# A change to a kernel

A Trainium2 kernel in Tile. Each change is traced through the code before it is run; then its result is given, and at the end why.

## The inputs

From the reference program:

~~~python
D_MODEL = 1024
BATCH = 1
SEQ = 2048
DEPTH = 1
HEAD_DIM = 64
MIX_WIDTH = D_MODEL
FOX_HEADS = (MIX_WIDTH // 2) // HEAD_DIM
SWA_Q_HEADS = (MIX_WIDTH // 2) // HEAD_DIM
SWA_KV_HEADS = 2
SWA_GROUP = SWA_Q_HEADS // SWA_KV_HEADS
WINDOW = 128
Q_BLOCK = 128
ROPE_THETA = 10000.0
RMS_EPS = 1e-6
FOX_W = FOX_HEADS * HEAD_DIM
SWA_W = SWA_Q_HEADS * HEAD_DIM
SWA_KV_W = SWA_KV_HEADS * HEAD_DIM
IN_SIZES = (FOX_W, FOX_W, FOX_W, FOX_HEADS, FOX_W, SWA_W, SWA_KV_W, SWA_KV_W, SWA_W)
IN_WIDTH = FOX_W * 4 + FOX_HEADS + SWA_W * 2 + SWA_KV_W * 2
kernel_name = "hybrid_fox_swa_sink_parallel_heads"
_drawn_inputs = setup_inputs
def setup_inputs(seed: int = 0) -> dict:
    key = jax.random.key(seed)
    ks = jax.random.split(key, 12)
    x = jax.random.normal(ks[0], (BATCH, SEQ, D_MODEL), jnp.float32)
    c = jax.random.normal(ks[1], (BATCH, D_MODEL), jnp.float32)
    positions = jnp.broadcast_to(jnp.arange(SEQ, dtype=jnp.int32)[None, :], (BATCH, SEQ))
    w_ada = jax.random.normal(ks[2], (DEPTH, D_MODEL, 3 * D_MODEL), jnp.float32) * (0.5 * D_MODEL ** -0.5)
    b_ada = jax.random.normal(ks[3], (DEPTH, 3 * D_MODEL), jnp.float32) * 0.02
    g_pre = 1.0 + 0.1 * jax.random.normal(ks[4], (DEPTH, D_MODEL), jnp.float32)
    w_in = jax.random.normal(ks[5], (DEPTH, D_MODEL, IN_WIDTH), jnp.float32) * D_MODEL ** -0.5
    b_fgate = jax.random.uniform(ks[6], (DEPTH, FOX_HEADS), jnp.float32, 1.0, 4.0)
    sinks = jax.random.normal(ks[7], (DEPTH, SWA_Q_HEADS), jnp.float32)
    w_out = jax.random.normal(ks[8], (DEPTH, MIX_WIDTH, D_MODEL), jnp.float32) * MIX_WIDTH ** -0.5
    g_post = 1.0 + 0.1 * jax.random.normal(ks[9], (DEPTH, D_MODEL), jnp.float32)
    return {"x": x, "c": c, "positions": positions, "w_ada": w_ada, "b_ada": b_ada,
            "g_pre": g_pre, "w_in": w_in, "b_fgate": b_fgate, "sinks": sinks,
            "w_out": w_out, "g_post": g_post}
def setup_inputs(seed=0):
    import zlib
    import numpy as np
    out = dict(_drawn_inputs(seed))
    spreads = {}
    factors = {'sinks': 8.0}
    for name, (base, spread) in spreads.items():
        noise = np.random.default_rng([zlib.crc32(name.encode()), seed]).standard_normal(out[name].shape)
        drawn = base * np.exp(spread * noise) if base else spread * noise
        out[name] = __import__('jax').numpy.asarray(drawn.astype(out[name].dtype))
    for name, factor in factors.items():
        out[name] = (out[name] * factor).astype(out[name].dtype)
    return out
~~~

## The kernel

This version passes the check below. Parts that the changes do not touch are left out, as marked.

~~~python
import math
from contextlib import ExitStack
import concourse.bass as bass
import concourse.tile as tile
from concourse import mybir
from concourse.bass_isa import ReduceOp
from concourse.masks import make_identity
from concourse._compat import with_exitstack
F32 = mybir.dt.float32
F16 = mybir.dt.float16
BF16 = mybir.dt.bfloat16
I32 = mybir.dt.int32
# ... lines 13 to 15 left out
P = 128
S = 2048
D = 1024
KT = D // P
NB = S // P
CH = 512
NCH = S // CH
# ... lines 23 to 26 left out
VB = P + 8
# ... lines 28 to 35 left out
def hybrid_layer(
    ctx: ExitStack,
# ... lines 38 to 51 left out
):
    nc = tc.nc
    V, A, G, PE, SP = nc.vector, nc.scalar, nc.gpsimd, nc.tensor, nc.sync
    xs, os_ = x[0], out[0]
    w_ada0, w_in0, w_out0 = w_ada[0], w_in[0], w_out[0]
    DRAM = bass.MemoryType.DRAM
    PSUM = bass.MemoryType.PSUM
    dram = ctx.enter_context(tc.tile_pool(name="dram", bufs=1, space=DRAM))
    bkx = ExitStack()
    ps_bk = bkx.enter_context(tc.tile_pool(name="ps_bk", bufs=1, space=PSUM, reuse_waits="tile"))
    psx = ExitStack()
    ps_x = psx.enter_context(tc.tile_pool(name="ps_x", bufs=5, space=PSUM, reuse_waits="tile"))
    const = ctx.enter_context(tc.tile_pool(name="const", bufs=1))
    small = ctx.enter_context(tc.tile_pool(name="small", bufs=4))
    o_d = [dram.tile([CH, D], F32, name=f"o_d{t}") for t in range(NCH)]
    z_d = dram.tile([KT, P, S], F32, name="z_d")
# ... lines 68 to 74 left out
    def rsqrt_mean(dst, ss, n):
        v = sm(n, "rs_v")
        V.tensor_scalar(v[:], ss, 1.0 / D, EPS, op0=ALU.mult, op1=ALU.add)
        y = sm(n, "rs_y")
        h = small.tile([P, n], I32, tag="rs_h", name="rs_h")
        V.tensor_scalar(h[:], v[:].bitcast(I32), 1, None, op0=ALU.logical_shift_right)
        V.tensor_scalar(y[:].bitcast(I32), h[:], -1, 0x5F3759DF, op0=ALU.mult, op1=ALU.add)
        V.tensor_scalar(v[:], v[:], -0.5, None, op0=ALU.mult)
        for it in range(3):
            t = sm(n, "rs_t")
            if n == 1:
                V.scalar_tensor_tensor(t[:], y[:], y[:], v[:], op0=ALU.mult, op1=ALU.mult)
            else:
                V.tensor_tensor(t[:], y[:], y[:], op=ALU.mult)
                V.tensor_tensor(t[:], t[:], v[:], op=ALU.mult)
            y2 = dst if it == 2 else sm(n, "rs_y")
            V.scalar_tensor_tensor(y2[:], t[:], 1.5, y[:], op0=ALU.add, op1=ALU.mult)
            y = y2
    def root_scale(dst, ss):
        h = small.tile([P, 1], I32, tag="rs_h", name="sc_h")
# ... lines 95 to 100 stand in the diff
    wpq = right.enter_context(tc.tile_pool(name="wpq", bufs=1, side="right"))
    mxp = right.enter_context(tc.tile_pool(name="mxp", bufs=3, side="right"))
    early = ExitStack()
    def early_pool(name, bufs):
        return early.enter_context(tc.tile_pool(name=name, bufs=bufs, side="right", reuse_waits="tile"))
    xin, hst, vbw = early_pool("xin", 4), early_pool("hst", 3), early_pool("vbw", 1)
# ... lines 107 to 113 stand in the diff
    wmx = const.tile([P, 32], F32, name="wmx")
    wmt = [const.tile([P, 32], F32, name=f"wmt{n}") for n in range(2)]
    V.memset(wmx[:], 0.0)
    Gp = const.tile([P, KT], F32, name="Gp")
    Shp = const.tile([P, KT], F32, name="Shp")
    ident = const.tile([P, P], F32, name="ident")
    identh = const.tile([P, P], F16, name="identh")
    lift = const.tile([P, 1], F32, name="lift")
    pfl = const.tile([P, 1], F32, name="pfl")
    csum = const.tile([P, 8, NB], F32, name="csum")
    dmask = const.tile([P, P], BF16, name="dmask")
    triu = const.tile([P, P], F32, name="triu")
    ones = const.tile([P, P], F32, name="ones")
    sil = const.tile([P, KT], F32, name="sil")
# ... lines 128 to 134 left out
    wsc = const.tile([P, KT], F32, name="wsc")
# ... lines 136 to 141 left out
    held, order_ = set(), [0, 1, 2]
# ... lines 143 to 155 left out
    def after(n, f):
        late.append([n, f])
# ... lines 158 to 165 left out
    def w_load(key, pieces, eng=None):
        width = VB if key == "vb" else P
        raw = (vbw if key == "vb" else wpool).tile([P, KT, width], F32, tag="wraw", name=f"wr_{key}")
        o = 0
        for col0, n in pieces:
            (eng or G).dma_start(raw[:, :, o:o + n], w_in0[:, col0:col0 + n].rearrange("(k p) n -> p k n", p=P))
            o += n
        wq[key] = [raw]
    def w_max(key):
# ... lines 175 to 178 left out
        def put():
            G.dma_start(md[:].rearrange("(b j) o -> b (j o)", b=4),
                    mt[:].rearrange("(b r) j -> b r j", b=4)[:, 0, :])
            wq[key].append(md)
        if lag[0]:
            after(lag[0], put)
        else:
            put()
    def w_back(key):
        mxr = mxp.tile([P, P], F32, tag="mxr", name="mxr")
        G.dma_start(mxr[:], wq[key].pop().rearrange("p o -> (p o)").partition_broadcast(P))
        wq[key].append(mxr)
    def w_scale(key):
        floor = key[:2] == "qk"
        raw, mxr = wq[key]
        if key in first:
# ... lines 195 to 205 left out
        wq[key] = [raw, pw, sw]
    def w_high(key):
        raw, pw, sw = wq[key]
        width = VB if key == "vb" else P
        pool = vbw if key == "vb" else wpq if key[0] in "qk" else wpool
        whl = pool.tile([P, 2, KT, width], F16, tag="whl", name=f"wh_{key}")
        A.activation(whl[:, 0], raw[:], AF.Identity, scale=sw[:])
        wq[key].append(whl)
    def w_low(key, part, parts=2):
        raw, pw, sw, whl = wq[key]
        ks = slice(KT * part // parts, KT * (part + 1) // parts)
        V.scalar_tensor_tensor(whl[:, 1, ks], raw[:, ks], sw[:], whl[:, 0, ks], op0=ALU.mult, op1=ALU.subtract)
        if part == parts - 1:
# ... lines 219 to 225 left out
    scl, isc, czs, kaps = {}, {}, {}, {}
    def col(name):
        return const.tile([P, 1], F32, name=name)
    def w_done(key):
        kind, j = key[:2], key[2:]
        pw = pws[key]
        if kind == "qk":
# ... lines 233 to 243 left out
        else:
            czs[key] = col(f"cz_{key}")
            V.tensor_scalar(czs[key][:], pw[:], pH[:], 2.0 ** -29, op0=ALU.mult, op1=ALU.mult)
            n = int(j) + (4 if kind == "zb" else 0)
            V.tensor_tensor(fac8[:, n:n + 1], kaps["vb" if kind == "zb" else f"va{j}"][:], czs[key][:], op=ALU.mult)
    def pieces(key):
# ... lines 250 to 252 left out
        if kind == "qk":
            return [(OFF_QA + j * 64, 64), (OFF_KA + j * 64, 64)]
        return [({"qb": OFF_QB, "kb": OFF_KB, "va": OFF_VA, "za": OFF_ZA, "zb": OFF_ZB}[kind] + j * P, P)]
    def proj_units(key, ci, evac):
        st_ = {}
        def unit(k):
            if k == 0:
                st_[0] = bank(True)
            whl, ps = wq[key], bk[st_[0]][:]
            for n, (a, b) in enumerate(((0, 0), (0, 1), (1, 0))):
                PE.matmul(ps, whl[:, a, k, :], hT[ci][:, b, k, :],
                          start=(k == 0 and n == 0), stop=(k == KT - 1 and n == 2))
            if k == KT - 1:
                evac(ps, lambda: release(st_[0]))
        return [lambda k=k: unit(k) for k in range(KT)]
    def value_units(key, ci, dst):
        st_ = {}
        def unit(n_):
            if n_ == 0:
                st_[0] = bank(True)
            whl, ps = wq[key], bk[st_[0]][:]
            u = n_ // 2
            for k in range(4 * (n_ % 2), 4 * (n_ % 2) + 4):
                for n, (a, b) in enumerate(((0, 0), (1, 0), (0, 1))):
                    PE.matmul(ps[:, u * P:(u + 1) * P], hT[ci][:, a, k, u * P:(u + 1) * P], whl[:, b, k, :],
                              start=(k == 0 and n == 0), stop=(k == KT - 1 and n == 2))
            if n_ == 7:
                hi, lo = dst()
                pv4 = ps.rearrange("p (t h d) -> p t h d", t=4, h=2)
                after(1, lambda: A.activation(hi, pv4, AF.Copy, scale=PS_SCALE))
                def low():
                    for h in range(2):
                        V.scalar_tensor_tensor(lo[:, :, h], pv4[:, :, h], PS_SCALE, hi[:, :, h],
                                               op0=ALU.mult, op1=ALU.subtract)
                    release(st_[0])
                after(2, low)
# ... lines 289 to 295 stand in the diff
                if lag[0]:
                    after(lag[0], store)
                else:
                    store()
            def store():
                G.dma_start(z_d[kt, :, ci * CH:(ci + 1) * CH], t[:])
# ... lines 302 to 308 stand in the diff
        else:
            xt[t] = (xlate["pool"] if t >= 12 else xin).tile([P, D], F32, tag="xt", name=f"xt{t}")[:]
        SP.dma_start(xt[t], xs[t * P:(t + 1) * P, :])
    def squares(ci, us=range(4)):
        if ci not in rstd:
            rstd[ci] = sm(4, "ss"), sm(4, "rst")
        for u in us:
            junk = hst.tile([P, D], BF16, tag="junk", name="junk", bufs=1)
            A.activation(junk[:], xt[ci * 4 + u], AF.Square, accum_out=rstd[ci][0][:, u:u + 1])
    def root(ci):
        ss, rst = rstd[ci]
        rsqrt_mean(rst, ss[:], 4)
    def normal(ci, us=range(4)):
        for u in us:
            t, r = ci * 4 + u, rstd[ci][1][:, u:u + 1]
            if ci == 0 or (ci == 1 and u % 2):
                A.activation(xt[t], xt[t], AF.Copy, scale=r)
            else:
                V.tensor_scalar(xt[t], xt[t], r, None, op0=ALU.mult)
    def turn(ci, k):
        px = ps_x.tile([P, CH], F32, tag="x", name="px")
        for u in range(4):
            PE.transpose(px[:, u * P:(u + 1) * P], xt[ci * 4 + u][:, k * P:(k + 1) * P], ident[:])
        hf = hst.tile([P, CH], F32, tag="hf", name="hf")
        hi, lo = hT[ci][:, 0, k, :], hT[ci][:, 1, k, :]
        high = k % 2 == 0 if ci else k in (0, 4)
        def scaled():
            for dst in ([hi] if high else []) + [hf[:]]:
                A.activation(dst, px[:], AF.Identity, scale=Gp[:, k:k + 1], bias=Shp[:, k:k + 1])
        def split():
            if not high:
                V.tensor_copy(hi, hf[:])
            V.tensor_tensor(lo, hf[:], hi, op=ALU.subtract)
        return scaled, split
    def turn_x(ci, k):
        scaled, split = turn(ci, k)
        after(1, scaled)
        after(2, split)
    def spread(g):
        gr, gc = slice(32 * g, 32 * g + 32), slice(g * CH, (g + 1) * CH)
        for r in range(4):
            rr = slice(32 * r, 32 * r + 32)
            SP.dma_start(cosT[rr, gc], cs_[gr, :])
            SP.dma_start(sinT[rr, gc], (sp_ if r % 2 else sn_)[gr, :])
    start = ExitStack()
    st = start.enter_context(tc.tile_pool(name="start", bufs=1, reuse_waits="tile"))
    wad = start.enter_context(tc.tile_pool(name="wad", bufs=8, reuse_waits="tile"))
    with tc.manual_schedule():
        rows = st.tile([P, P], F32, name="rows")
        posi = st.tile([P, CH], I32, name="posi")
        ifr = st.tile([P, 1], F32, name="ifr")
        A.dma_start(ifr[:], inv_freq)
        for g in range(4):
            A.dma_start(posi[32 * g:32 * g + 32, :], positions[0, g * CH:(g + 1) * CH].partition_broadcast(32))
# ... lines 363 to 365 left out
        SP.dma_start(rows[0:8], c[0].rearrange("(k p) -> k p", p=P))
        SP.dma_start(rows[8:16], g_pre[0].rearrange("(k p) -> k p", p=P))
        SP.dma_start(rows[16:40], b_ada[0].rearrange("(k p) -> k p", p=P))
        wa = {}
        def load_ada(half, k):
            wa[half, k] = wad.tile([P, D], F32, tag="wa", name=f"wa{half}{k}")
            SP.dma_start(wa[half, k][:], w_ada0[k * P:(k + 1) * P, half * D:(half + 1) * D])
# ... lines 373 to 375 left out
        for key in first[:2]:
            w_load(key, pieces(key))
        G.dma_start(snk[:], sinks[0].partition_broadcast(P))
        G.dma_start(bfg[:], b_fgate[0].partition_broadcast(P))
        V.tensor_copy(identh[:], ident[:])
        PE.transpose(bk[0][:, :P], rows[:], ident[:])
        cols = st.tile([P, 40], F32, name="cols")
        V.tensor_copy(cols[:], bk[0][:, :40])
        th = st.tile([P, KT], F32, name="th")
        A.activation(th[:], cols[:, 0:8], AF.Tanh, scale=0.5)
        hc = st.tile([P, KT], F32, name="hc")
        V.tensor_scalar(hc[:], cols[:, 0:8], 0.5, None, op0=ALU.mult)
        V.scalar_tensor_tensor(sil[:], th[:], 1.0, hc[:], op0=ALU.add, op1=ALU.mult)
        silb = st.tile([P, KT, 32], F32, name="silb")
        V.tensor_copy(silb[:], sil[:].unsqueeze(2).broadcast_to([P, KT, 32]))
        sel = st.tile([P, P], F32, name="sel")
# ... lines 392 to 395 left out
        arow = [st.tile([P, D], F32, name=f"arow{n}") for n in range(2)]
# ... lines 397 to 402 left out
        def ada_row(half, n):
            A.activation(arow[half][:, n * CH:(n + 1) * CH], pm[half][n][:], AF.Copy)
# ... lines 405 to 412 left out
        zero = st.tile([P, 2 * P], F32, name="zero")
        V.memset(zero[:], 0.0)
        bm1 = st.tile([P, 2 * P], F32, name="bm1")
        G.affine_select(bm1[:], zero[:], [[-1, 2 * P]], ALU.is_ge, NEG, base=P, channel_multiplier=1)
        G.affine_select(bmask[:], bm1[:], [[1, 2 * P]], ALU.is_ge, NEG, base=-1, channel_multiplier=-1)
        dm32 = st.tile([P, P], F32, name="dm32")
        G.affine_select(dm32[:], zero[:, :P], [[-1, P]], ALU.is_ge, NEG, base=0, channel_multiplier=1)
        G.affine_select(triu[:], ones[:], [[1, P]], ALU.is_ge, 0.0, base=0, channel_multiplier=-1)
        ang = st.tile([P, CH], F32, name="ang")
        kh = st.tile([P, CH], F32, name="kh")
        kl = st.tile([P, CH], F32, name="kl")
# ... lines 424 to 430 left out
        V.tensor_tensor(kl[:], kl[:], kh[:], op=ALU.subtract)
        rest, parts = TWO_PI, []
        for _ in range(3):
            e = math.floor(math.log2(rest))
            q = 2.0 ** (e - 11)
            part = math.floor(rest / q) * q
            parts.append(part)
            rest -= part
        for part in parts:
            for kk in (kh, kl):
                V.scalar_tensor_tensor(ang[:], kk[:], -part, ang[:], op0=ALU.mult, op1=ALU.add)
# ... lines 442 to 446 left out
        A.activation(sp_[:], ang[:], AF.Sin)
        V.scalar_tensor_tensor(kh[:], ang[:], -1.0, ang[:], op0=ALU.mult, op1=ALU.max)
        V.tensor_scalar(kh[:], kh[:], -1.0, math.pi / 2, op0=ALU.mult, op1=ALU.add)
        A.activation(cs_[:], kh[:], AF.Sin)
        A.activation(sn_[:], sp_[:], AF.Copy, scale=-1.0)
        A.activation(dmask[:], dm32[:], AF.Copy)
        def col8(name):
            return st.tile([P, KT], F32, name=name)
# ... lines 455 to 458 left out
        w_load("zb0", pieces("zb0"), SP)
        for t in range(4, 8):
            load_x(t)
        w_load("zb1", pieces("zb1"), SP)
        for k in range(0, KT, 2):
            ada_two(1, k)
        mx3 = st.tile([P, 3], F32, name="mx3")
        for n, key in enumerate(first[:2]):
            V.tensor_reduce(mx3[:, n:n + 1], wq[key][0][:], axis=AX.XY, op=ALU.max, apply_absolute_value=True)
        def over_all(cols_, dst, name):
            n = cols_.shape[1]
            PE.transpose(bk[0][0:n, 0:P], cols_, ident[:])
            m = st.tile([n, 1], F32, name=f"m{name}")
            V.tensor_reduce(m[:], bk[0][0:n, 0:P], axis=AX.X, op=ALU.max)
            d = st.tile([n, n], F32, name=f"d{name}")
# ... lines 474 to 477 left out
        for n, key in enumerate(first[:2]):
# ... lines 479 to 494 left out
        pre = st.tile([P, 1], F32, name="pre")
# ... lines 496 to 505 left out
        rm = st.tile([P, 2], F32, name="rm")
# ... lines 507 to 509 left out
        rmx = st.tile([P, 1], F32, name="rmx")
# ... lines 511 to 518 left out
        bm = st.tile([P, 1], F32, name="bm")
# ... lines 520 to 522 left out
        ipH = st.tile([P, 1], F32, name="ipH")
# ... lines 524 to 542 left out
        for key in ("kb", "vb"):
# ... lines 544 to 547 left out
    def open_fox():
# ... lines 549 to 552 left out
        fxv = right.enter_context(tc.tile_pool(name="fxv", bufs=1, side="right", reuse_waits="tile"))
        vt = fx["vt"] = fxv.tile([P, NB, 8, VW], F16, name="vt")
        fx["lk"] = fxv.tile([P, 3, NB], F16, name="lk")
        fx["lq"] = [fxv.tile([P, 2, 4], F16, name=f"lq{n}") for n in range(2)]
        fx["cst"] = cst = fxv.tile([P, 2, XR], F16, name="cst")
# ... lines 558 to 565 left out
    def swa_pool(name, bufs, **kw):
        return swa.enter_context(tc.tile_pool(name=name, bufs=bufs, reuse_waits="tile", **kw))
    op_ = swa_pool("op", 3)
    onp = swa_pool("onp", 2)
    stp = swa_pool("stp", 2)
# ... lines 571 to 574 left out
    xlate["pool"] = xlx.enter_context(tc.tile_pool(name="xlate", bufs=4, reuse_waits="tile"))
    fl = fap.tile([P, NB, 8], F32, name="fl")
    kst = [kvp.tile([P, 2, S], F16, name=f"kst{g}") for g in range(2)]
    vb = kvp.tile([P, NB, 2, P], F16, name="vb")
    turn_lag = [0]
    def evac_rope(ci, finish, pool):
        cols_ = slice(ci * CH, (ci + 1) * CH)
        def evac(ps, free):
            qf = swt.tile([P, CH], F32, tag="qf", name="qf")
            qs = swt.tile([P, CH], F32, tag="qs", name="qs")
            qc = op_.tile([P, CH], F32, tag="tz", name="qc")
            stg = (pool or abp).tile([P, 2, CH], F16, tag="st", name="stb")
            def copy():
                A.activation(qf[:], ps, AF.Copy, scale=PS_SCALE)
                for r in range(4):
                    SP.dma_start(qs[32 * r:32 * r + 32, :], qf[32 * (r ^ 1):32 * (r ^ 1) + 32, :])
            def cos():
                V.scalar_tensor_tensor(qc[:], ps, PS_SCALE, cosT[:, cols_], op0=ALU.mult, op1=ALU.mult)
                free()
            def low():
                V.tensor_tensor(stg[:, 1, :], qc[:], stg[:, 0, :], op=ALU.subtract)
                finish(stg)
            after(1, copy)
            after(2, cos)
            d = turn_lag[0]
            after(5 + d, lambda: G.tensor_tensor(qs[:], qs[:], sinT[:, cols_], op=ALU.mult))
            after(6 + d, lambda: V.tensor_tensor(qc[:], qc[:], qs[:], op=ALU.add))
            after(7 + d, lambda: A.activation(stg[:, 0, :], qc[:], AF.Copy))
            after(8 + d, low)
        return evac
    def kb_units(ci):
        cols_ = slice(ci * CH, (ci + 1) * CH)
        def finish(stg):
            for g in range(2):
                for h in range(2):
                    SP.dma_start(kst[g][64 * h:64 * h + 64, :, cols_], stg[64 * g:64 * g + 64, :, :])
        return proj_units("kb", ci, evac_rope(ci, finish, stp))
    def vb_units(ci):
        st_ = {}
        def unit(n_):
# ... lines 615 to 618 left out
            ps = bk[st_[u // 2]][:, o:o + VB]
            for k in range(4 * (n_ % 2), 4 * (n_ % 2) + 4):
                for n, (a, b) in enumerate(((0, 0), (1, 0), (0, 1))):
                    PE.matmul(ps, hT[ci][:, a, k, u * P:(u + 1) * P], whl[:, b, k, :],
                              start=(k == 0 and n == 0), stop=(k == KT - 1 and n == 2))
            if n_ % 4 == 3:
                t0, n = 4 * ci + 2 * (u // 2), st_[u // 2]
                ps2 = bk[n][:, 0:2 * VB].rearrange("p (t c) -> p t c", t=2)
                def high():
                    for h in range(2):
                        A.activation(vb[:, t0:t0 + 2, h, 0:64], ps2[:, :, 64 * h:64 * h + 64], AF.Copy, scale=PS_SCALE)
                def low():
                    for h in range(2):
                        V.scalar_tensor_tensor(vb[:, t0:t0 + 2, h, 64:128], ps2[:, :, 64 * h:64 * h + 64], PS_SCALE,
                                               vb[:, t0:t0 + 2, h, 0:64], op0=ALU.mult, op1=ALU.subtract)
# ... lines 634 to 636 left out
                after(1, high)
                after(2, low)
        return [lambda n=n: unit(n) for n in range(8)]
    def gates():
# ... lines 641 to 644 left out
        def logs():
            A.activation(na, na, AF.Exp)
            A.activation(na, na, AF.Ln, bias=1.0)
# ... lines 648 to 670 left out
        after(1, logs)
        after(3, total)
        after(4, sums)
# ... lines 674 to 678 left out
    class Pair:
# ... lines 680 to 694 left out
        def maxima(self):
            key = f"qb{self.j}"
            snk2 = snk[:, 2 * self.j:2 * self.j + 2]
            self.sm_ = sws.tile([P, 2, 2, 2 * P + 1], F32, tag="ss", name="sm_")
            m = sm(4, "b_m")
            self.nb = sm(4, "b_nb")
            for e, (i, k0, nk) in enumerate(self.blocks):
                w = nk * P
                G.tensor_copy(self.sm_[:, e, :, w:w + 1], snk2.unsqueeze(2))
                for h in range(2):
                    V.tensor_tensor_reduce(self.sm_[:, e, h, :w], self.pss[:, h, e * 2 * P:e * 2 * P + w],
                                           bmask[:, 2 * P - w:], scale=scl[key][:], scalar=snk2[:, h:h + 1],
                                           op0=ALU.add, op1=ALU.max, accum_out=m[:, 2 * e + h:2 * e + h + 1])
                V.tensor_scalar(self.nb[:, 2 * e:2 * e + 2], m[:, 2 * e:2 * e + 2], -1.0, LIFT,
                                op0=ALU.mult, op1=ALU.add)
        def exps(self):
            self.rs = sm(4, "b_rs")
            for e, (i, k0, nk) in enumerate(self.blocks):
                for h in range(2):
                    p, c = self.sm_[:, e, h, :nk * P + 1], slice(2 * e + h, 2 * e + h + 1)
                    A.activation(p, p, AF.Exp, bias=self.nb[:, c], accum_out=self.rs[:, c])
        def split(self):
            n = self.nt * P
            m = 8 * self.j + self.i // 2
            part = [ring[(2 * m + a) % 3] for a in range(2)]
            self.ptt = ptp.tile([P, 2, 8, P], F16, tag="pt", name="ptb")
# ... lines 721 to 724 left out
            cuts = [(p, [t[:, at * P:at * P + k * p.shape[2]].rearrange("p (k c) -> p k c", k=k) for t in part])
                    for p, at, k in cuts]
            def high():
                for p, (hi, lo) in cuts:
                    A.activation(hi, p, AF.Copy)
                SP.dma_start_transpose(self.ptt[:, 0, 0:self.nt, :], part[0][:, 0:n])
            def low():
                for p, (hi, lo) in cuts:
                    V.tensor_tensor(lo, p, hi, op=ALU.subtract)
                SP.dma_start_transpose(self.ptt[:, 1, 0:self.nt, :], part[1][:, 0:n])
                self.rinv = sm(4, "b_ri")
                V.reciprocal(self.rinv[:], self.rs[:])
            after(1, high)
            after(2, low)
        def pv(self):
# ... lines 740 to 748 left out
            def out_():
                on = onp.tile([P, 2, P], F32, tag="on", name="on")
                V.tensor_tensor(on[:].rearrange("p e (h d) -> p (e h) d", h=2), po[:],
                                self.rinv[:].unsqueeze(2).broadcast_to([P, 4, 64]), op=ALU.mult)
                G.dma_start(o_d[i // 4][(i % 4) * P:(i % 4 + 2) * P, (4 + j) * P:(5 + j) * P]
                            .rearrange("(e p) c -> p e c", p=P), on[:])
            after(1, out_)
    pkeys, punits = [], []
    def add(key, us):
        if key not in pkeys and key not in ("kb", "vb"):
            at = len(punits) - (24 if key[:2] == "za" else 0)
            leads = (46, 36, 26, 15, 11, 8, 7, 5) if key[:2] in ("va", "zb") else (46, 36, 26, 14, 9, 6, 4, 3)
            fs = (lambda: w_load(key, pieces(key)), lambda: w_max(key), lambda: w_back(key), lambda: w_scale(key),
                  lambda: w_high(key), lambda: w_low(key, 0), lambda: w_low(key, 1), lambda: w_done(key))
            for n, f in enumerate(fs):
                if key == "zb0":
                    if n >= 3:
                        events.setdefault(n + 9, []).append(f)
                elif key == "zb1":
                    if n >= 3:
                        events.setdefault((18, 20, 22, 24, 25)[n - 3], []).append(f)
                else:
                    events.setdefault(max(at - leads[n], n), []).append(f)
        if key not in pkeys:
            pkeys.append(key)
        punits.extend(us)
    events = {}
    others = []
    for kind, j in (("zb", 0), ("zb", 1), ("va", 0), ("zb", 2), ("zb", 3), ("va", 1), ("va", 2)):
        key = f"{kind}{j}"
        others += [(key, va_units(j, ci) if kind == "va" else proj_units(key, ci, evac_z(4 + j, key, ci)))
                   for ci in range(NCH)]
# ... lines 781 to 797 left out
    for ci in range(NCH):
        n0 = len(punits)
        add("kb", kb_units(ci))
        add("vb", vb_units(ci))
        if ci < 3:
            add(*others[ci])
            add(*others[NCH + ci])
            mine, punits[n0:] = punits[n0:], []
            at_ = [14, 16, 18, 20, 22, 24, 26, 28] if ci else [17, 19, 21, 23, 25, 27, 29, 31]
            for n, u in enumerate(mine):
                punits.append(u)
                if n in at_:
                    punits.append(lambda ci=ci, k=at_.index(n): turn_x(ci + 1, k))
# ... lines 811 to 818 left out
    n0 = len(punits)
# ... lines 820 to 822 left out
    add(*others[NCH - 1])
    add("qb0", qb_units(0, 1))
    add(*others[2 * NCH - 1])
    N_PRO = len(punits)
    qbs = [(f"qb{c_ // 4}", qb_units(c_ // 4, c_ % 4)) for c_ in range(2, 16)]
    n_o = 2 * NCH
    for n, (key, us) in enumerate(qbs):
        add(key, us)
        lim = 2 * NCH + n + 1 if n + 1 < len(qbs) else len(others)
# ... lines 832 to 834 left out
    N_SWA = len(punits)
    for ci in range(2):
        add("va3", va_units(3, ci))
    def evac_qk(hd, ci):
        cols_ = slice(ci * CH, (ci + 1) * CH)
        def evac(ps, free):
            T = Ts[hd % 2]
            stg = stp.tile([P, 2, CH], F16, tag="st", name="stq")
            def lo():
                V.scalar_tensor_tensor(stg[:, 1, :], ps, PS_SCALE, stg[:, 0, :], op0=ALU.mult, op1=ALU.subtract)
                free()
                for n in range(2):
                    SP.dma_start(T[0:64, n, cols_], stg[0:64, 0, :])
                SP.dma_start(T[64:128, 3, cols_], stg[64:128, 0, :])
                SP.dma_start(T[0:64, 2:4, cols_], stg[64:128, :, :])
                SP.dma_start(T[64:128, 1, cols_], stg[0:64, 1, :])
            after(1, lambda: A.activation(stg[:, 0, :], ps, AF.Copy, scale=PS_SCALE))
            after(2, lo)
        return evac
    def qk_units(hd, ci):
        return proj_units(f"qk{hd}", ci, evac_qk(hd, ci))
    def za_units(hd, n):
        j, ci = hd // 2, 2 * (hd % 2) + n
        return proj_units(f"za{j}", ci, evac_z(j, f"za{j}", ci))
    for ci in range(NCH):
        add("qk0", qk_units(0, ci))
    N_QK0 = len(punits)
    for ci in range(2, NCH):
        add("va3", va_units(3, ci))
# ... lines 864 to 873 stand in the diff
        for _ in range(n):
            for f in events.pop(pos[0], []):
                f()
            punits[pos[0]]()
            pos[0] += 1
            if each:
                each()
    cnt = [0]
    def tick2():
        cnt[0] += 1
        if cnt[0] % 2 == 0:
            tick()
    swa_order = tc.manual_schedule()
    with swa_order:
# ... lines 888 to 894 left out
        ring = [(stp if n < 2 else spp).tile([P, 2, CH], F16, tag="st", name=f"sp{n}")[:]
# ... lines 896 to 904 left out
        for n, wd in enumerate(windows):
            goal = base + (N_SWA - base) * (n + 1) // NW
            todo = goal - pos[0]
            part = [todo * (m + 1) // 4 - todo * m // 4 for m in range(4)]
# ... lines 909 to 911 left out
            fill(part[0])
            tick()
            fill(part[1])
# ... lines 915 to 920 left out
            fill(part[2])
            tick()
            fill(part[3])
# ... lines 924 to 938 left out
    def fox_pool(name, bufs, **kw):
        return fox.enter_context(tc.tile_pool(name=name, bufs=bufs, reuse_waits="tile", **kw))
# ... lines 941 to 945 left out
    foxl, foxo = ExitStack(), ExitStack()
    op_ = foxl.enter_context(tc.tile_pool(name="opa", bufs=2, reuse_waits="tile"))
    stp = foxl.enter_context(tc.tile_pool(name="stpa", bufs=3, reuse_waits="tile"))
    fxq = fox_pool("fxq", 1, side="right")
    gat = fox_pool("gat", 1, side="right")
# ... lines 951 to 954 left out
    def w_square(m):
        if m:
            t = wsq.pop(m - 1)[:]
            A.activation(t, t, AF.Square, accum_out=wss[:, m - 1:m])
        if m < 32:
            wsq[m] = wsp.tile([P, 2 * P], F32, tag="wsq", name="wsq")
            SP.dma_start(wsq[m][:], w_out0[m // 4 * P:(m // 4 + 1) * P, m % 4 * 2 * P:(m % 4 + 1) * 2 * P])
# ... lines 962 to 967 left out
    cmask = gat.tile([P, CH], BF16, name="cmask")
    fxs = ExitStack()
    fxp = fxs.enter_context(tc.tile_pool(name="fxp", bufs=3, side="right", reuse_waits="tile"))
    fxh = fxs.enter_context(tc.tile_pool(name="fxh", bufs=3, side="right", reuse_waits="tile"))
    gacc = gat.tile([P, D], F32, name="gacc")
    gw = {}
    def gate_load(k):
        gw[k] = gat.tile([P, D], F32, tag="gw", name=f"gw{k}")
        src = {KT: b_ada[0, 2 * D:3 * D].partition_broadcast(P), KT + 1: g_post[0].partition_broadcast(P)}
        G.dma_start(gw[k][:], src[k] if k in src else w_ada0[k * P:(k + 1) * P, 2 * D:3 * D])
    def gate_use(k):
        if k == 0:
            V.tensor_scalar(gacc[:], gw[k][:], sil[:, 0:1], None, op0=ALU.mult)
        elif k < KT:
            V.scalar_tensor_tensor(gacc[:], gw[k][:], sil[:, k:k + 1], gacc[:], op0=ALU.mult, op1=ALU.add)
        elif k == KT:
            for n in range(2):
                cc = slice(n * CH, (n + 1) * CH)
                pg = bk[bank()][:]
                PE.matmul(pg, ones[:], gacc[:, cc], start=True, stop=True)
                V.tensor_tensor(gw[k][:, cc], pg, gw[k][:, cc], op=ALU.add)
            V.tensor_copy(gacc[:], gw[k][:])
        else:
            V.tensor_tensor(gacc[:], gacc[:], gw[k][:], op=ALU.mult)
    def const_rows(n, slot):
        px = bk[bank()][:]
        PE.matmul(px[0:XR, 0:P], fx["cst"][:, slot // 2, :], identh[:], start=True, stop=True)
        for c_ in range(NCH):
            after(1, lambda c_=c_: A.activation(
                Ts[n][64:XR, slot, c_ * CH:(c_ + 1) * CH].rearrange("p (u q) -> p u q", u=4),
                px[64:XR, 0:P].unsqueeze(1).broadcast_to([XR - 64, 4, P]), AF.Copy))
    def ext_rows(cols, w, places):
        px = bk[bank()][:]
        PE.matmul(px[0:w, 0:P], cols, identh[:], start=True, stop=True)
        rw = fxr.tile([48, P], F16, tag="rw", name="rw")
        def put():
            A.activation(rw[0:w, :], px[0:w, 0:P], AF.Copy)
            for c0, n, dst in places:
                SP.dma_start(dst, rw[c0:c0 + n, :])
        after(1, put)
    vt, lk, lq = fx["vt"], fx["lk"], fx["lq"]
    Ts = [fxq.tile([P, 4, S], F16, name=f"T{n}") for n in range(2)]
    def key_limbs(hd):
        cv = sm(NB, "a_cv")
        V.tensor_scalar(cv[:], csum[:, hd, :], isc[f"qk{hd}"][:], None, op0=ALU.mult)
# ... lines 1013 to 1023 left out
    def max_units(hd, ci):
        T = Ts[hd % 2]
        def seg(u, pc):
# ... lines 1027 to 1036 left out
            else:
                V.tensor_tensor_reduce(mx[:, :w], mx[:, :w], cmask[:, CH - w:], scale=1.0, scalar=2 * NEG,
                                       op0=ALU.add, op1=ALU.max, accum_out=m3[:, u, pc:pc + 1])
# ... lines 1040 to 1058 left out
    class Step:
# ... lines 1060 to 1067 left out
        def scores(self):
            T, ci = Ts[self.hd % 2], self.ci
            self.st = ps_st.tile([P, 2 * CH], F32, tag="st", name="sta")
            for b, u0, o in self.blocks:
# ... lines 1072 to 1075 left out
                PE.matmul(self.st[:, o:o + w], T[:, 3, kb_], T[:, 1, qc], start=True, stop=False)
                PE.matmul(self.st[:, o:o + w], T[0:XR, 2, kb_], T[0:XR, 0, qc], start=False, stop=True)
        def exp32(self):
            self.p32 = fxp.tile([P, 2 * CH], F32, tag="p32", name="p32")
            A.activation(self.p32[:, :self.w], self.st[:, :self.w], AF.Exp, scale=scl[f"qk{self.hd}"][:], bias=lift[:])
            if self.blocks[0][0] >= 4 * self.ci:
                n = self.blocks[1][2]
                pd = self.p32[:, :2 * n].rearrange("p (b q) -> p b q", b=2)[:, :, :P]
                G.affine_select(pd, pd, [[0, 2], [1, P]], ALU.is_ge, 0.0, base=0, channel_multiplier=-1)
        def high(self):
            self.ph = fxh.tile([P, 2, 2 * CH], F16, tag="ph", name="pha")
            A.activation(self.ph[:, 0, :self.w], self.p32[:, :self.w], AF.Copy)
        def low(self):
            V.tensor_tensor(self.ph[:, 1, :self.w], self.p32[:, :self.w], self.ph[:, 0, :self.w], op=ALU.subtract)
        def pv(self):
# ... lines 1091 to 1102 left out
            if self.last:
                rinv = sm(4, "a_ri")
                V.reciprocal(rinv[:], po[:, :, 64])
                on = op_.tile([P, 4, 64], F32, tag="ona", name="ona")
                V.tensor_tensor(on[:], po[:, :, 0:64], rinv[:].unsqueeze(2).broadcast_to([P, 4, 64]), op=ALU.mult)
                SP.dma_start(o_d[self.ci][:, hd * 64:(hd + 1) * 64].rearrange("(u p) d -> p u d", p=P), on[:])
        po_ = {}
    steps = []
    for hd in range(8):
        for ci in range(NCH):
            bl = [[b, b + 1] for b in range(0, 4 * ci + 4, 2)]
            steps += [Step(hd, ci, b, n == 0, n == len(bl) - 1) for n, b in enumerate(bl)]
    NS = len(steps) // 8
    munits, ext = [], None
    for hd in range(8):
        for ci in range(NCH):
            us, ext2 = max_units(hd, ci)
# ... lines 1120 to 1126 stand in the diff
        nonlocal op_, stp
        foxl.close()
# ... lines 1129 to 1138 stand in the diff
        V.reciprocal(fm[:], fm[:])
        V.tensor_tensor(ysc[:], wrt[:], fm[:], op=ALU.mult)
        V.tensor_scalar(wsc[:], fac8[:], ysc[:], None, op0=ALU.mult)
    w_raw = {}
    def w_out_load(m):
        k, cc = m % KT, slice((m // KT) * CH, (m // KT + 1) * CH)
        w_raw[m] = stp.tile([P, CH], F32, tag="st", name=f"wo{m}")
        SP.dma_start(w_raw[m][:], w_out0[k * P:(k + 1) * P, cc])
    def w_out_split(m):
        k, cc = m % KT, slice((m // KT) * CH, (m // KT + 1) * CH)
# ... lines 1149 to 1155 stand in the diff
        def load(self):
            t = self.t
            rows_ = slice(t * P, (t + 1) * P)
            self.o = Ts[0][:, t % 2, :].bitcast(F32)
            SP.dma_start(self.o, o_d[t // 4][(t % 4) * P:(t % 4 + 1) * P, :])
            self.z = Ts[0][:, 2 + t % 2, :].bitcast(F32).rearrange("p (k n) -> p k n", k=KT)
            SP.dma_start(self.z, z_d[:, :, rows_].rearrange("k p n -> p k n"))
        def turn(self, lag):
            px = [bk[bank()][:].rearrange("p (k n) -> p k n", k=4) for _ in range(2)]
            for k in range(KT):
                PE.transpose(px[k // 4][:, k % 4, :], self.o[:, k * P:(k + 1) * P], ident[:])
            self.hl = wpool.tile([P, 2, KT, P], F16, tag=("whl", "wraw")[self.t % 2], name="oz")
            self.sc = sm(1, "w_pw")
            hi, lo = self.hl[:, 0], self.hl[:, 1]
            gs = sm(1, "w_mx")
            def gate():
                for h in range(2):
                    z = self.z[:, 4 * h:4 * h + 4, :]
                    V.tensor_tensor(z, px[h], z, op=ALU.mult)
            def squares_():
                junk = stp.tile([P, KT, P], BF16, tag="st", name="zj")
                A.activation(junk[:], self.z, AF.Square, accum_out=gs[:])
            def scale_():
                pg = bk[bank()][:, 0:1]
                PE.matmul(pg, ones[:], gs[:], start=True, stop=True)
                root_scale(self.sc[:], pg)
            after(1, gate)
            after(2, squares_)
            after(lag, scale_)
            after(lag + 1, lambda: A.activation(hi, self.z, AF.Copy, scale=self.sc[:]))
            after(lag + 2, lambda: V.scalar_tensor_tensor(lo, self.z, self.sc[:], hi, op0=ALU.mult, op1=ALU.subtract))
        def product(self, n, k):
            cc = slice(n * CH, (n + 1) * CH)
            if k == 0:
                self.b = bank(True)
                if n == 0:
                    self.ss = sm(2, "y_ss")
                else:
                    self.x = oio["x"]()
                    SP.dma_start(self.x[:], xs[self.t * P:(self.t + 1) * P, :])
            py, b = bk[self.b][:], self.b
            for m_, (i, j) in enumerate(((0, 0), (0, 1), (1, 0))):
                PE.matmul(py, self.hl[:, i, k, :], w_slot(8 * j + k)[:, cc],
                          start=(k == 0 and m_ == 0), stop=(k == KT - 1 and m_ == 2))
            if k < KT - 1:
                return
            def evac():
                if n == 0:
                    self.y = oio["y"]()
                junk = stp.tile([P, 2, CH], BF16, tag="st", name="yj")
                A.activation(junk[:, 0, :], py, AF.Square, accum_out=self.ss[:, n:n + 1])
                V.tensor_tensor(self.y[:, cc], py, gacc[:, cc], op=ALU.mult)
                release(b)
            after(1, evac)
            if n == 1:
                last = self.t == NB - 1
                after(2 if last else 4, self.root)
                after(2 if last else 7, self.store)
        def root(self):
            ss = self.ss
            inv = sm(1, "w_sw")
            V.tensor_tensor(inv[:], self.sc[:], ysc[:], op=ALU.mult)
            V.reciprocal(inv[:], inv[:])
            V.tensor_tensor(ss[:, 0:1], ss[:, 0:1], ss[:, 1:2], op=ALU.add)
            V.tensor_scalar(ss[:, 0:1], ss[:, 0:1], inv[:], inv[:], op0=ALU.mult, op1=ALU.mult)
            rst = sm(1, "y_rs")
            rsqrt_mean(rst, ss[:, 0:1], 1)
            V.tensor_tensor(rst[:], rst[:], inv[:], op=ALU.mult)
            self.rst = rst
        def store(self):
            y, rst = self.y, self.rst
            parts = 2 if self.t == NB - 1 else 1
            for n in range(parts):
                cc = slice(n * D // parts, (n + 1) * D // parts)
                V.scalar_tensor_tensor(y[:, cc], y[:, cc], rst[:], self.x[:, cc], op0=ALU.mult, op1=ALU.add)
                SP.dma_start(os_[self.t * P:(self.t + 1) * P, cc], y[:, cc])
# ... lines 1232 to 1247 left out
            ounits[opos[0]]()
            opos[0] += 1
            if each:
                each()
    with tc.manual_schedule():
        mi = 0
        V.memset(cmask[:], 0.0)
        V.tensor_copy(cmask[:, 3 * P:], dmask[:])
        for n in range(2):
            for slot in (2, 0):
                const_rows(n, slot)
                tick()
        fill(8, tick2)
        key_limbs(0)
# ... lines 1262 to 1268 stand in the diff
                mi += 1
            tick2()
# ... lines 1271 to 1277 stand in the diff
        w_acc = 0
        lag[0] = 4
# ... lines 1280 to 1287 stand in the diff
            todo = []
            nmn = m_goal - mi
            a = b = 0
            while a < npn or b < nmn:
                if b >= nmn or (a < npn and a * nmn <= b * npn):
                    todo.append(lambda: fil(1))
                    a += 1
                else:
                    todo.append(munits[mi + b])
                    b += 1
            mi = m_goal
            half = (len(todo) + 1) // 2
            if r == 2 and hd + 1 < 8:
                key_limbs(hd + 1)
            if hd == 7 and r:
                for m in w_at.get(r + 3, []):
                    w_out_load(m)
            stp_.exp32()
            tick()
            if s:
                steps[s - 1].low()
            if hd == 7:
                for m in w_at.get(r, []):
                    w_out_split(m)
            for u in todo[:half]:
                u()
            stp_.high()
            if s + 1 < len(steps):
                steps[s + 1].scores()
            tick()
            if s >= PV_LAG:
                steps[s - PV_LAG].pv()
            for u in todo[half:]:
                u()
            if r == 3 and hd + 1 < 8:
                key_rows(hd + 1)
            if hd == 7 and r == 0:
                open_out()
            if hd == 7 and r == 0:
                for m in w_at[2] + w_at[3]:
                    w_out_load(m)
            if hd == 7 and r in (4, 6):
                outs[r // 2 - 2].load()
            if hd == 7 and r in (6, 8):
                outs[r // 2 - 3].turn(4)
            if s % 4 == 1 and s // 4 <= 32:
                w_square(s // 4)
            if s == 136:
                w_root()
            if s % 8 == 2 and s // 8 < KT + 2:
                gate_load(s // 8)
            if s % 8 == 7 and s // 8 < KT + 2:
                gate_use(s // 8)
        assert pos[0] == len(punits) and mi == len(munits) and opos[0] == N_IN and not events
        tick()
        steps[-1].low()
        for n in range(PV_LAG, 0, -1):
# ... lines 1345 to 1351 left out
    foxo.close()
# ... lines 1353 to 1356 left out
_OUTS = [((1, S, D), "float32")]
# ... lines 1358 to 1379 left out
~~~

## The check

Each version is built for the chip and then run in the instruction-level simulator with its race detector on. The run must end, and the outputs must be finite and agree with the reference within bounds. A version can fail by a data race, a semaphore race, a deadlock, NaN or inf, wrong values, a read of memory that it has not written, or a refusal by the build. The simulator fills memory that was never written with NaN and refuses most reads of bytes that still belong to an earlier tile. Tile gives a tile its slot at its first write; tiles of one tag take their slots in the order in which the code first writes them, while other ready work may be reordered; a deadlock over slots is found when the kernel is built. The race detector takes semaphore waits and drains, with what follows from them, as order. Queue order serves between TensorE's matmuls and transposes, except in the row-tile case below; on another engine it does not order a compute instruction's write after an earlier compute instruction's read, whatever the distance. It also counts as data races, when nothing orders them, two engines on one PSUM bank and 32-partition quadrant, reads included; two matmuls from different row tiles of one tiling mode into one bank and quadrant; and two Pool instructions in which different Q7 cores both read or both write the same 16 partitions, the cores being counted from each operand's start partition. A wait on an engine's compute instruction covers its earlier compute instructions. Most reads of SBUF or PSUM bytes last written under another tensor's name are refused, padding included.

## Change 1, to the kernel above

~~~diff
--- before.py
+++ after.py
@@ -95,6 +95,7 @@
         V.tensor_scalar(h[:], ss.bitcast(I32), 1, None, op0=ALU.logical_shift_right)
         V.tensor_scalar(dst.bitcast(I32), h[:], -1, 0x5F3759DF + (15 << 23), op0=ALU.mult, op1=ALU.add)
     right = ExitStack()
+    hpb = ctx.enter_context(tc.tile_pool(name="hpb", bufs=1))
     hpx = ExitStack()
     hpool = hpx.enter_context(tc.tile_pool(name="hpool", bufs=1))
     wpool = right.enter_context(tc.tile_pool(name="wpool", bufs=2, side="right"))
@@ -107,7 +108,7 @@
     trig = early_pool("trig", 1)
     swx = ExitStack()
     swc = swx.enter_context(tc.tile_pool(name="swc", bufs=1))
-    hT = [hpool.tile([P, 2, KT, CH], F16, name=f"hT{i}") for i in range(NCH)]
+    hT = [(hpool if i < 2 else hpb).tile([P, 2, KT, CH], F16, name=f"hT{i}") for i in range(NCH)]
     cosT = swc.tile([P, S], F32, name="cosT")
     sinT = swc.tile([P, S], F32, name="sinT")
     pH = const.tile([P, 1], F32, name="pH")
@@ -289,7 +290,7 @@
         return [lambda n=n: unit(n) for n in range(8)]
     def evac_z(kt, key, ci):
         def evac(ps, free):
-            t = op_.tile([P, CH], F32, tag="tz", name="tz")
+            t = (stp if "w" in oio else op_).tile([P, CH], F32, tag=("st" if "w" in oio else "tz"), name="tz")
             def mul():
                 V.scalar_tensor_tensor(t[:], t[:], 1.0, ps, op0=ALU.add, op1=ALU.mult)
                 free()
@@ -302,7 +303,7 @@
             after(1, lambda: A.activation(t[:], ps, AF.Tanh, scale=czs[key][:]))
             after(2, mul)
         return evac
-    xt, rstd, xlate = {}, {}, {}
+    xt, rstd, xlate, oio = {}, {}, {}, {}
     def load_x(t):
         if t // 4 == 1:
             xt[t] = hT[3][:, (t % 4) // 2, 4 * (t % 2):4 * (t % 2) + 4, :].rearrange("p k n -> p (k n)").bitcast(F32)
@@ -864,10 +865,10 @@
     N_V3 = len(punits)
     for hd in range(1, 9):
         for part in range(6):
-            if part in (3, 5):
-                add(f"za{(hd - 1) // 2}", za_units(hd - 1, (part - 3) // 2))
+            if part > 3:
+                add(f"za{(hd - 1) // 2}", za_units(hd - 1, part - 4))
             elif hd < 8:
-                add(f"qk{hd}", qk_units(hd, (0, 1, 2, 0, 3)[part]))
+                add(f"qk{hd}", qk_units(hd, part))
     windows = [Pair(j, i) for j in range(4) for i in range(0, NB, 2)]
     pos = [0]
     def fill(n, each=None):
@@ -1120,7 +1121,7 @@
             munits += us[:2] + ([ext] if ext else []) + us[2:]
             ext = ext2
     munits += [lambda: None, lambda: None, ext]
-    M_HEAD, M_LEAD, PV_LAG = 44, 26, 2
+    M_HEAD, M_LEAD, PV_LAG, P_LEAD, P_LAST = 44, 26, 2, 14, 16
     def w_slot(n):
         return oio["w"][:, n // KT, n % KT, :]
     def open_out():
@@ -1129,10 +1130,17 @@
         hpx.close()
         wo = foxo.enter_context(tc.tile_pool(name="wo", bufs=1, reuse_waits="tile"))
         op_ = foxo.enter_context(tc.tile_pool(name="opo", bufs=2, reuse_waits="tile"))
-        stp = foxo.enter_context(tc.tile_pool(name="stpo", bufs=6, reuse_waits="tile"))
-        oxy = foxo.enter_context(tc.tile_pool(name="oxy", bufs=2, reuse_waits="tile"))
-        oio["x"] = lambda: oxy.tile([P, D], F32, tag="xr", name="xr")
-        oio["y"] = lambda: oxy.tile([P, D], F32, tag="yg", name="yg")
+        stp = foxo.enter_context(tc.tile_pool(name="stpo", bufs=5, reuse_waits="tile"))
+        oxy = [hT[2][:, a, 4 * b:4 * b + 4, :].rearrange("p k n -> p (k n)").bitcast(F32)
+               for a in range(2) for b in range(2)]
+        def rotate(key, views):
+            n = [0]
+            def next_():
+                n[0] += 1
+                return views[n[0] % 2]
+            oio[key] = next_
+        rotate("x", oxy[:2])
+        rotate("y", oxy[2:])
         oio["w"] = wo.tile([P, 2, KT, D], F16, name="wohl")
         fm = sm(1, "w_p2")
         V.tensor_reduce(fm[:], fac8[:], axis=AX.X, op=ALU.max)
@@ -1149,7 +1157,6 @@
         raw, hi = w_raw.pop(m), w_slot(k)[:, cc]
         A.activation(hi, raw[:], AF.Copy, scale=wsc[:, k:k + 1])
         V.scalar_tensor_tensor(w_slot(8 + k)[:, cc], raw[:], wsc[:, k:k + 1], hi, op0=ALU.mult, op1=ALU.subtract)
-    oio = {}
     class Out:
         def __init__(self, t):
             self.t = t
@@ -1262,7 +1269,7 @@
         key_rows(0)
         tick()
         while pos[0] < N_V3 or mi < M_LEAD:
-            if pos[0] < N_V3:
+            if pos[0] < N_V3 + P_LEAD:
                 fill(1)
             if mi < M_LEAD and pos[0] >= N_QK0 - 10:
                 munits[mi]()
@@ -1271,7 +1278,7 @@
         for _ in range(3):
             tick()
         steps[0].scores()
-        p0, p_tot = pos[0], len(punits) - pos[0]
+        p0, p_tot = N_V3, len(punits) - N_V3
         w_at = {2: [0], 3: [1], 4: [2], 5: [3], 6: [4], 8: [5], 10: [6], 11: [7], 12: [8], 13: [9], 14: [10],
                 15: [11, 12], 16: [13, 14], 17: [15]}
         w_all = sum(s.w for s in steps[:7 * NS])
@@ -1280,8 +1287,10 @@
         for s, stp_ in enumerate(steps):
             hd, r = divmod(s, NS)
             w_acc += stp_.w
-            npn = p0 + min(p_tot, 14 + p_tot * w_acc // w_all) - pos[0]
+            npn = p0 + P_LEAD + (p_tot - P_LEAD - P_LAST) * w_acc // w_all - pos[0]
             fil = fill
+            if hd == 7 and r < 8:
+                npn = len(punits) - P_LAST + P_LAST * (r + 1) // 8 - pos[0]
             if hd == 7 and r >= 8:
                 npn, fil = N_IN * max(r - 9, 0) // (NS - 10) - opos[0], ofill
             m_goal = min(len(munits), M_LEAD + int(round((s + 1) * M_HEAD / NS)))
~~~

### Trace

1. Hunks in order.
- `hpb` is a new left pool (bufs=1), opened before `hpool`.
- `hT[2]` and `hT[3]` move from `hpool` to `hpb`. Each is 2·8·512·2 = 16 KiB per partition.
- `evac_z` takes its tile from `stp` tag "st" once "w" is in `oio`, otherwise from `op_` tag "tz".
- `oio` is created beside `xt`, and the later `oio = {}` is removed.
- The unit order per head becomes four qk parts, then two za parts.
- `P_LEAD` = 14 and `P_LAST` = 16 are new.
- In `open_out`, `stpo` goes from 6 to 5 buffers. The `oxy` pool becomes four 4 KiB views of `hT[2]`, rotated by `rotate`.
- The fill loop and `npn` follow the new counts.

2. Unit counts. `p0 + P_LEAD + (p_tot - P_LEAD - P_LAST) * w_acc // w_all` equals `len(punits) - 16` when `w_acc == w_all`, at the end of head 6. `NS` is 2+4+6+8 = 20. In head 7, `P_LAST * (r + 1) // 8` gives 2 units at each r from 0 to 7. The 16 units left are `za_units(7, 0)` and `za_units(7, 1)`, so ci = 2·(7%2)+n = 2 and 3. `hpx.close()` at r = 0 removes only `hT[0]` and `hT[1]`, which nothing left reads. Closed.

3. Key weights under the new order. Call the start of a head's block S. The next qk key has at = S+48, so its `w_high` event (lead 9) is at S+39. The qk units now end at S+31, so the single `wpq` buffer is free by then. In the old order the last qk unit was S+39 and the event ran just before it. A write on ScalarE therefore stood in the code before the last TensorE read of the old tile, and that passed. So a slot may wait on work written later in the code, provided that work is on another engine and is not behind the wait. For `wraw`, qk lives S-46..S-4, za S-38..S+4 and the next qk from S+2, so two are live. Closed.

4. Space at `open_out`. Freed on the left: `hpool` 32 KiB, `opa` 2·(2+1) = 6 KiB, `stpa` 3·2 = 6 KiB, in all 45056 bytes. Taken: `wo` 32768, `opo` with "ona" alone 2·1024 = 2048, `stpo` 5·2048 = 10240, in all 45056. The sums agree exactly. The "tz" tag no longer reaches `opo`, because `oio["w"]` is set in `open_out` before any later `evac`. Closed for these pools.

5. Views of `hT[2]`. Are the za matmuls for ci = 2 finished before x or y writes land there? Those units end at r = 3, and x is loaded only by `product` with n = 1, y only by its `evac`, both after r = 9. The accesses are to one tensor, so they are tracked. Whether view t+2 can be written before `store` of t depends on the tick spacing after the loop, which is left out (lines 1232 to 1247 and 1345 to 1351).

6. Tag "st" in `stpo` now has 5 slots for w_out chunks, `tz`, `zj` and `yj`. Loads run at r with `w_at.get(r + 3)`; splits run at r with `w_at.get(r, [])`, after the first `tick()` of the step. Chunks 0 and 1 load at r = 0.
- r = 2: loads 3, live 0..3; then splits 0.
- r = 4: `tz` of ci = 2 in the first tick (unit 7 ended r = 3), live 2, 3, 4, tz = 4.
- r = 8: load 7, second `tz`, live 5, 6, 7, tz = 4.
- r = 9: load 8, `zj` of the second `turn`, live 6, 7, 8, tz, zj = 5. `zj` ends with its one instruction.
- r = 10: load 9, live 6, 7, 8, 9, tz = 5. The store of `tz`, 4 ticks after `mul`, comes in this step.
- r = 11: load 10, live 7..10 = 4.
- r = 12: load 11 and 12, live 8..12 = 5; then split 8.
- r = 13: load 13 fills slot five, live 9..13. Load 14 has no slot until split 9.

7. Is the wait at r = 13 a cycle? The load of 14 is on SP. Split 9 is an `A.activation` and a `V.scalar_tensor_tensor`; its data came from an earlier SP load. Nothing printed between them on ScalarE or VectorE needs an SP load issued after 14. As in step 3, this only delays. At r = 14 load 15 likewise waits on SP for split 10. Both close as stalls.

8. After split 10 at r = 14, chunks 11, 12, 13, 14 and 15 own all five slots. Does another first write of tag "st" come on ScalarE before split 11? Split 11 is at r = 15, after the first tick. `product` at k = 7 queues `after(1, evac)`, and `evac` writes `yj` with `A.activation(junk[:, 0, :], py, AF.Square, ...)`. The unit count by step r is `N_IN * max(r - 9, 0) // (NS - 10)`. `N_IN` is on a left-out line; the printed lines of this loop turn only `outs[0]` and `outs[1]`, so two n = 0 products, 16 units, is the natural reading.

9. With 16 units: r = 13 reaches 6 and r = 14 reaches 8. `todo` at r = 14 is [u6, u7] and half is 1, so u6 runs before the second tick and u7 after it. The `evac` of u7 therefore runs in the first `tick()` of r = 15, before `w_out_split(11)`. ScalarE order there is `exp32`, the Square into `yj`, then the Copy of split 11. `yj` needs a slot of chunks 11..15; the first release is split 11, behind it on the same engine. The Trainium skill's PSUM page says that the ScalarE queue is strict FIFO, and `tc.manual_schedule()` keeps the written order, so the Square waits for an instruction that waits behind it.

10. Does the finding hang on 16? With 32 units, r = 14 reaches 16 and u15 is in the second half, so an `evac` again falls in the first tick of r = 15. With 24, u7 runs in the first half at r = 13 and its `evac` in that step's second tick, after split 9, with 10..14 holding five slots and split 10 later on ScalarE. Both block too. Only a small count such as 8 moves the first `evac` past the splits.

11. Check against the old count. With 6 slots, r = 13 holds 9..14 and r = 14 holds 10..15, exactly six, and at r = 15 the five chunks plus `yj` are six. So the old pool just sufficed, without the added `tz` user. The cut to 5 removes the one slot that `yj` used.

12. Remaining places. The new `evac_z` operands are the same shape and memory as before. `oio` exists before `evac_z` is called. The views are 4·512·2 = 4096 bytes, [P, 1024] in F32, contiguous and aligned, legal for DMA and VectorE.

13. Weighing. Space and the moved tiles close. The view rotation stays open only on unseen lines. The slot cycle in "st" follows for 16, 24 or 32 early units and comes at r = 15 of head 7, when the kernel is built. The forecast is a deadlock over slots. The remaining doubt is the unseen `N_IN` and how far the builder may reorder ScalarE work.

Verdict before the run: it deadlocks (chance of passing: 22 in 100).

### Result

The version deadlocked.

~~~text
DeadlockException: Deadlock detected!
Tile yj_14695 (needed by I-14696, InstActivation from kernel.py::1213) is waiting for a slot of tag 'st' of pool 'stpo' (bufs=5); all of that tag's slots are held by wo11_14551, wo12_14553, wo13_14603, wo14_14605, wo15_14645.
If the tiles on a line above must be live at the same time, raise bufs= for their tag or give some of them another tag.
  line 1385, in kernel: with _tile.TileContext(nc) as tc:
~~~

## Trying a fix

Step 9 found this fault. In the message, `yj_14695` is its Square into `yj` at `py`, `bufs=5` is the cut `stpo`, and `wo11` to `wo15` are the chunks that hold the slots. `yj` needs room outside tag "st"; `hT[3]` is idle after the za units.

~~~diff
--- before.py
+++ after.py
@@ -1210,6 +1210,6 @@
                 if n == 0:
                     self.y = oio["y"]()
-                junk = stp.tile([P, 2, CH], BF16, tag="st", name="yj")
-                A.activation(junk[:, 0, :], py, AF.Square, accum_out=self.ss[:, n:n + 1])
+                junk = hT[3][:, 0, 0, :].bitcast(BF16)
+                A.activation(junk, py, AF.Square, accum_out=self.ss[:, n:n + 1])
                 V.tensor_tensor(self.y[:, cc], py, gacc[:, cc], op=ALU.mult)
                 release(b)
~~~

The Square no longer asks for a slot, so split 11 can follow it on ScalarE. No space is added: `hT[3]` stays open, and its last za reads are written by r = 7, before any `yj`. Its 512 two-byte elements match `py`. The chunk loads still only stall. Risks are a `zj` of a later tile in the full window, and the `hT[2]` views reused before a store; both rest on left-out lines, where the likely unit spacing leaves room. Chance of passing: 80 in 100.

The patched version passed the check.

The pass confirms that `yj` in tag "st" closed the cycle and that a row of `hT[3]` is free for it. The reuse of the `hT[2]` views, which the forecast left to unseen lines, also held in the simulator; the patched version was not run on a chip. The patch cures the fault and gives up nothing of the change; every such Square now shares one row. Loading chunk 15 into an `hT[3]` view is another place, untested.

## Why change 1 failed

Tile gives a tile its slot at its first write, and `tc.manual_schedule()` keeps ScalarE's written order. A first write that finds every slot held can wait only for a release that needs no work standing behind that write, on its own engine or through another. Before the change the sixth buffer of `stpo` protected these lines: it was free when the scratch tile of `evac` was written.

On a chip. The build stops while the instructions are being ordered, so no program exists and nothing reaches a chip.

The trace in hindsight. Steps 8 and 9 decided it, and the build named the same tiles. The pass after `yj` alone left the tag also bears out steps 6 and 7: the chunk loads only stall.

Step 13 is false for one case: the cycle "follows for 16, 24 or 32 early units and comes at r = 15". For 24 units, 24·4//10 = 9 at r = 13 and 24·3//10 = 7 at r = 12, so u7 sits in the first half and the block falls at r = 13, as step 10 has it.

Steps 8 to 10 rested on the unseen `N_IN`; the holders named in the message fit 16 or 32, not 24. The view rotation left open in step 5 still rests on left-out lines, but the patched version ran with it and passed.

To carry over. When a pool's `bufs` is cut, list the tag's live tiles step by step and include one-instruction scratch tiles: each needs a slot that is free at its first write, or that is freed by work which does not depend on anything behind that write.
